# A change to a kernel

A Trainium2 kernel in raw Bass. Each change is traced through the code before it is run; then its result is given, and at the end why.

## The inputs

From the reference program:

~~~python
D_MODEL = 1024
BATCH = 1
SEQ = 256
DEPTH = 2
HEAD_DIM = 64
MOBA_HEADS = D_MODEL // (2 * HEAD_DIM)
MOBA_BLOCK = 256
MOBA_TOPK = 3
NSA_HEADS = D_MODEL // (2 * HEAD_DIM)
NSA_KV_GROUPS = 2
NSA_HEADS_PER_GROUP = NSA_HEADS // NSA_KV_GROUPS
NSA_CMP_BLOCK = 32
NSA_CMP_STRIDE = 16
NSA_CMP_HIDDEN = 256
NSA_SLC_BLOCK = 64
NSA_TOPN = 16
NSA_WINDOW = 512
NSA_FORCE_SCORE = 1e6
FOX_HEADS = D_MODEL // HEAD_DIM
D_FF = 4 * D_MODEL
REL_BUCKETS = 32
REL_MAX_DISTANCE = 1024
QUERY_BLOCK = 128
SEQ_ALIGN = MOBA_BLOCK
RMS_EPS = 1e-5
NEG_INF = -1e30
MOBA_W = MOBA_HEADS * HEAD_DIM
NSA_W = NSA_HEADS * HEAD_DIM
NSA_KV_W = NSA_KV_GROUPS * HEAD_DIM
EVEN_SPLITS = (MOBA_W, MOBA_W, MOBA_W, NSA_W) + (NSA_KV_W,) * 6 + (3 * NSA_HEADS,)
EVEN_IN = sum(EVEN_SPLITS)
FOX_W = FOX_HEADS * HEAD_DIM
ODD_SPLITS = (FOX_W, FOX_W, FOX_W, FOX_HEADS)
ODD_IN = sum(ODD_SPLITS)
N_BIAS_HEADS = MOBA_HEADS + NSA_HEADS
DEPTH_2 = 1
D_MIX = D_MODEL
D_POOL = D_MIX // 2
Q_BLOCK = 128
def setup_inputs(seed=0):
    out = dict(first_inputs(seed))
    for name, value in second_inputs(seed + 1).items():
        if name != "x":
            out[name + "_2"] = value
    return out
def setup_inputs(seed=0):
    import zlib
    import numpy as np
    out = dict(_drawn_inputs(seed))
    spreads = {}
    factors = {'mix_norm': 5.207,
     'cmp_pos_k': 8.0,
     'final_norm': 2.842,
     'b_ada_2': 2.908,
     'g_ffn1_2': 7.293,
     'g_mix_2': 4.866,
     'pool_scale_2': 6.509,
     'g_ffn2_2': 7.564}
    for name, (base, spread) in spreads.items():
        noise = np.random.default_rng([zlib.crc32(name.encode()), seed]).standard_normal(out[name].shape)
        drawn = base * np.exp(spread * noise) if base else spread * noise
        out[name] = jnp.asarray(drawn.astype(out[name].dtype))
    for name, factor in factors.items():
        out[name] = (out[name] * factor).astype(out[name].dtype)
    return out
~~~

## The kernel

This version passes the check below. Parts that the changes do not touch are left out, as marked.

~~~python
from contextlib import ExitStack
from functools import partial
import numpy as np
import concourse.bass as bass
from concourse import mybir
F32 = mybir.dt.float32
F32R = mybir.dt.float32r
ALU = mybir.AluOpType
ACT = mybir.ActivationFunctionType
AX_X = mybir.AxisListType.X
P = 128
T = 256
TT = T // P
D = 1024
KT = D // P
HD = 64
HEADS = 8
UNIT = 2048
HALF = UNIT // 2
RING = 4
FF1 = 4096 // T
FF2 = 2816 // T
N_CMP = 15
V1W = 792
BIG = 1e30
SW = 384
REL = 2 * P + T - 1
N_ADA = 9 * KT
ADA_BUFS = 3
# ... lines 30 to 35 left out
FIRST = {}
N_UNITS = 0
# ... lines 38 to 47 stand in the diff
PAIR = 3 * HD
NSA_V = 4 * PAIR
VW = {"even": NSA_V + HD + 4 * 2 * HD, "fox": 8 * PAIR, "dil": 4 * PAIR}
BANK_A = (0, 1, 3, 6)
BANK_B = (4, 7, 2, 5)
# ... lines 53 to 58 left out
        self.tag, self.j, self.u, self.part, self.parts = tag, j, u, part, parts
# ... lines 60 to 65 left out
    scored, turned = [], []
    for tag, j, parts, length in units:
        for part in range(2 if tag.startswith("out") and j == 2 else parts):
# ... lines 69 to 87 left out
def close_tiles(ticks, first, tiles_before=0):
# ... lines 89 to 128 left out
def build(nc, stream, ada, cols, x, c_row, rel_table, rel_pick, dil_bias, pool_mat, b_forget, final_norm, g_final, out):
    ctx = ExitStack()
    with ctx:
        base = [-(-nc.sbuf_base // 64) * 64]
        def place(name, shape, dt=F32, at=None):
            size = -(-int(np.prod(shape[1:])) * 4 // 64) * 64
            if at is None:
                at = base[0]
                base[0] += size
            return nc.alloc_sbuf_tensor_at(name, list(shape), dt, offset=at)
        def sem(name):
            return ctx.enter_context(nc.semaphore(name))
        raw_at = base[0]
        raw = place("raw", [P, RING, UNIT])
        w_lo = place("w_lo", [P, RING, UNIT], F32R, at=raw_at)
        w_hi = place("w_hi", [P, RING, UNIT], F32R)
        a_hi = place("a_hi", [P, KT, T], F32R)
        a_lo = place("a_lo", [P, KT, T], F32R)
# ... lines 147 to 153 left out
        TILE = 2 * T * 4
# ... lines 155 to 166 left out
        pooledT = place("pooledT", [P, 4, T], at=kl_at + 6 * TILE)
        V_at = base[0]
        V_all = place("V_all", [P, 2 * TT * VW["fox"]], F32R)
# ... lines 170 to 176 stand in the diff
        dil_b = place("dil_b", [P, HEADS, T], at=bias_at)
        row = place("row", [P, D], at=bias_at + 2 * D * 4)
        gate_row = place("gate_row", [P, D], at=bias_at + 3 * D * 4)
        soft_at = base[0]
        logit = place("logit", [P, 2, SW])
        prob = place("prob", [P, 4, SW])
        probT_hi = place("probT_hi", [P, 2, SW], F32R)
# ... lines 184 to 190 stand in the diff
        cum = place("cum", [16, T], at=soft_at + 4 * T * 4)
        wf_hi = place("wf_hi", [P, KT, 16], F32R, at=soft_at + 5 * T * 4)
        wf_lo = place("wf_lo", [P, KT, 16], F32R, at=soft_at + 5 * T * 4 + KT * 64)
# ... lines 194 to 205 left out
        stat = place("stat", [P, 16, 2])
        fin = place("fin", [P, TT, 16])
        modc = place("modc", [P, N_ADA])
        gainc = place("gainc", [P, 3 * KT])
# ... lines 210 to 221 left out
        def pc_(name, n, k=0):
            return par[:, COLS[name] + k:COLS[name] + k + n]
        ident = pc_("ident", P)
# ... lines 225 to 227 left out
        ps = [ctx.enter_context(nc.psum_tensor(f"bank{i}", [P, 512], F32)) for i in range(8)]
# ... lines 229 to 235 left out
        raw_landed = [sem(f"raw_landed{i}") for i in range(RING)]
        first_landed = [sem("first_landed0"), sem("first_landed1")]
        hi_ready = sem("hi_ready")
# ... lines 239 to 245 stand in the diff
        inv_ready = sem("inv_ready")
        h_final = sem("h_final")
        sums_done = sem("sums_done")
        rows_scaled = sem("rows_scaled")
        bank_turned = sem("bank_turned")
        act_high = sem("act_high")
        act_split = sem("act_split")
# ... lines 253 to 301 left out
        rows_shifted = sem("rows_shifted")
# ... lines 303 to 310 left out
        c_landed = sem("c_landed")
        silu_ready = sem("silu_ready")
        ada_landed = [sem(f"ada_landed{i}") for i in range(ADA_BUFS)]
        ada_done = sem("ada_done")
        gain_ready = sem("gain_ready")
# ... lines 316 to 318 left out
        row_landed = sem("row_landed")
# ... lines 320 to 373 left out
        NORMS = ["mix0", "mlp0", "mix1", "mlp1", "gf1", "gmix", "gf2", "last"]
        NORM = {n: 2 * i for i, n in enumerate(NORMS)}
        TURN = {n: 8 * i for i, n in enumerate(NORMS)}
        TURN_BANKS = {n: (BANK_B if "mix" in n else BANK_A,) * 2 for n in NORMS}
        TURN_BANKS["gf1"] = (BANK_B, BANK_A)
        EPS = {n: (1e-5 if n in ("mix0", "mlp0", "mix1", "mlp1") else 1e-6) for n in NORM}
        EPS_FINAL = 1e-5
# ... lines 381 to 398 stand in the diff
            sp.dma_start(h[:, 0, :], x[0:P, :]).then_inc(x_landed[0], 16)
            for part in range(2):
                part_ = slice(HALF * part, HALF * part + HALF)
                sp.dma_start(raw[:, 0, part_], stream[0][:, part_]).then_inc(first_landed[part], 16)
# ... lines 403 to 413 left out
        def wait_raw(engine, u, part):
            if u == 0:
                engine.wait_ge(first_landed[part], 16)
            else:
                engine.wait_ge(raw_landed[u % RING], 16 * (u // RING + (u % RING != 0)))
        @block.gpsimd
        def _(pool):
# ... lines 421 to 432 left out
            def scale(first, last):
                for i in range(first, last):
                    pool.wait_ge(weight_ready, i + 1)
                    for t, lo, hi in ((1, 0, 256), (0, 256, 384)):
# ... lines 437 to 448 stand in the diff
            pool.dma_start(bfor[:, :], b_forget).then_inc(bfor_landed, 16)
            pool.wait_ge(pool_step, 1)
            zeros(slice(0, 6), 0)
# ... lines 452 to 454 left out
            pool.dma_start(rel_band[:, :, :], bass.AP(rel_dram, 0, [[1, P], [REL + 1, 16], [1, T]])).then_inc(rel_landed, 16)
# ... lines 456 to 465 stand in the diff
            pool.dma_start(cum_dram[:, :], cum[:, :]).then_inc(cum_stored, 16)
# ... lines 467 to 485 stand in the diff
            steps = [0]
            def chain(ins):
                steps[0] += 1
                ins.then_inc(act_step, 1)
# ... lines 490 to 495 stand in the diff
                    part_ = slice(HALF * part, HALF * part + HALF)
                    nc.scalar.activation(w_hi[:, u % RING, part_], raw[:, u % RING, part_], ACT.Copy).then_inc(hi_ready, 1)
                    halves[0] += 1
# ... lines 499 to 514 stand in the diff
            def sums_of_squares(name, t):
                n = NORMS.index(name)
                if t == 0:
                    nc.scalar.activation(stat[:, 10, :], stat[:, 9, :], ACT.Sqrt)
                for k in range(2):
                    if name == "mix0":
# ... lines 521 to 532 stand in the diff
                    nc.scalar.activation(stat[:, 3, t:t + 1], stat[:, 2, t:t + 1], ACT.Sqrt).then_inc(root_ready, 1)
                else:
                    nc.scalar.activation(fin[:, t, 10:12], fin[:, t, 4:6], ACT.Sqrt).then_inc(root_ready, 1)
            def turned(name, t, gain, shift=None):
# ... lines 537 to 571 stand in the diff
                if keys:
                    act.wait_ge(zeros_ready, 4 if key[0] == "qk_fox" else 2)
                two = k_two if keys else q_two
                for b in range(2):
                    src = ps[bank][HD * b:HD * b + HD, :].rearrange("p (a b) -> p a b", a=2)
# ... lines 577 to 622 left out
            def begin(name, gates=None):
# ... lines 624 to 638 left out
                for n, bank in enumerate(HIDDEN_BANKS[name]):
                    act.wait_ge(hid_turned, 2 * BEGIN[name] + 2)
                    nc.scalar.activation(hid_hi[:, n, :], ps[bank][:, :], ACT.Copy).then_inc(act_feat, 1)
# ... lines 642 to 647 stand in the diff
                    if kind == "F":
# ... lines 649 to 659 left out
            def silu_of_c(n):
                act.wait_ge(c_landed, 16 * n)
                nc.scalar.activation(silu_row[:, :], silu_row[:, :], ACT.Silu).then_inc(silu_ready, 1)
# ... lines 663 to 678 left out
            def even_extras(tick):
# ... lines 680 to 708 left out
                if tick.at("km0", 0, 0):
# ... lines 710 to 712 left out
                    nc.scalar.activation(vcmp[0:15, :, :], ps[7][0:15, 256:384], ACT.Copy).then_inc(vcmp_ready, 1)
                for where, chunks in ((("km0", 0, 1), (0, 1)), (("km1", 0, 0), (2, 3))):
                    if tick.at(*where):
                        for c in chunks:
                            act.wait_ge(cprobsT, c + 1)
                            nc.scalar.activation(pcT[c][0:15, :, :], ps[(7, 2)[c % 2]][0:15, :].rearrange("p (a b) -> p a b", a=2),
# ... lines 719 to 725 stand in the diff
            def fox_extras(tick):
                if tick.at("v_fox", 3, 0):
# ... lines 728 to 732 left out
                if tick.at("qk_fox", 0, 1):
# ... lines 734 to 742 stand in the diff
            advance(FIRST["uv_dil"] + 4)
            def dil_extras(tick):
                if tick.at("uv_dil", 2, 1):
# ... lines 746 to 756 left out
                if tick.at("qk_dil", 1, 1):
                    for c in range(2):
                        act.wait_ge(y_done, c + 1)
                        for k in range(2):
                            m = 2 * c + k
                            ins = nc.scalar.activation(q_two[:, 4 + m, 0, :], ps[(7, 2)[c]][:, k * T:(k + 1) * T],
# ... lines 763 to 768 stand in the diff
                squares("last", t)
        @block.vector
        def _(dve):
            steps = [0]
            def chain(ins):
                steps[0] += 1
                ins.then_inc(dve_step, 1)
# ... lines 776 to 784 stand in the diff
                    halves[0] += 1
# ... lines 786 to 795 stand in the diff
            def add(name, sums, gate, t, k):
                if (t, k) == (1, 1):
                    dve.wait_ge(unit_used, FIRST[sums] + dict(PHASES)[sums])
                else:
                    dve.wait_ge(sums_done, SUMS[sums] + 2 * t + k + 1)
                half = slice(512 * k, 512 * k + 512)
                to = h[:, t, half]
                bank = (BANK_B if sums.startswith("out") else BANK_A)[2 * t + k]
                if gate is None:
                    nc.vector.tensor_tensor(to, ps[bank][:, :], to, ALU.add).then_inc(h_ready, 1)
                else:
                    chain(nc.vector.tensor_tensor(tok[:, t, half], ps[bank][:, :], gate[:, half], ALU.mult))
                    nc.vector.tensor_tensor(to, to, tok[:, t, half], ALU.add).then_inc(h_ready, 1)
            def inverse_root(name, t):
                n = NORM[name]
                dve.wait_ge(sumsq, squares_before(name, t) + 2)
                nc.vector.tensor_scalar(stat[:, 2, t:t + 1], stat[:, 0, t:t + 1], stat[:, 1, t:t + 1], EPS[name],
                                        ALU.add, ALU.add).then_inc(mean_ready, 1)
                dve.wait_ge(root_ready, n + t + 1)
                v, y, b = stat[:, 2, t:t + 1], stat[:, 5, t:t + 1], stat[:, 6, t:t + 1]
# ... lines 816 to 833 stand in the diff
                                               op0=ALU.mult, op1=ALU.add).then_inc(mean_ready, 1)
                dve.wait_ge(root_ready, NORM["gf1"] + t + 1)
                v, y, b = f[:, 4:6], f[:, 6:8], f[:, 8:10]
# ... lines 837 to 863 stand in the diff
                            ins = nc.vector.scalar_tensor_tensor(
                                out=a_lo[:, kt, ts], in0=ps[TURN_BANKS[name][t][c]][:, (kt % 2) * P:(kt % 2 + 1) * P],
                                scalar=gain[:, kt:kt + 1], in1=a_hi[:, kt, ts].bitcast(F32), op0=ALU.mult, op1=ALU.subtract)
                    ins.then_inc(act_split, 1)
            def norm_turn(name, sums, gain, shift=None, gate=None):
# ... lines 869 to 899 stand in the diff
                for b in range(2):
                    dve.wait_ge(feat_hi, 2 * STACK_NO[key] + b + 1)
                    rows_ = slice(HD * b, HD * b + HD)
                    src = ps[bank][rows_, :].rearrange("p (a b) -> p a b", a=2)
# ... lines 904 to 916 left out
            def mixer(kind, ticks, extras):
                prev = None
                for tick in ticks:
# ... lines 920 to 947 left out
                    if prev is not None:
                        for n in prev.closed:
                            m, bank, c0 = TILES[kind][n]
                            dve.wait_ge(tile_hi, TILES_BEFORE[kind] + (n | 1 if kind == "even" and n < 4 else n) + 1)
                            nc.vector.tensor_tensor(q_two[:, m, 1, :], ps[bank][:, c0:c0 + T], q_two[:, m, 0, :].bitcast(F32),
                                                    ALU.subtract).then_inc(tile_split, 1)
                    prev = tick
            def hidden_part(x, slot):
                dve.wait_ge(hid_ready, x * 3 + 1)
                nc.vector.tensor_copy(hid_hi[:, slot, :], hid_f[:, :]).then_inc(hid_ready, 1)
# ... lines 958 to 963 stand in the diff
                nc.vector.tensor_tensor_reduce(part, part, silu_row[:, :], 1.0, 0.0, ALU.mult, ALU.add,
                                               modc[:, p:p + 1]).then_inc(ada_done, 1)
            def begin(name, gated=False):
# ... lines 967 to 973 left out
                for n, bank in enumerate(HIDDEN_BANKS[name]):
                    dve.wait_ge(act_feat, act_feat_before[name] + n + 1)
                    nc.vector.tensor_tensor(hid_lo[:, n, :], ps[bank][:, :], hid_hi[:, n, :].bitcast(F32), ALU.subtract).then_inc(hid_ready, 3)
# ... lines 977 to 983 stand in the diff
                    if kind == "F":
# ... lines 985 to 987 left out
                        if j >= 3:
                            dve.wait_ge(unit_used, u0 + MLP_ORDER.index(("R", j - 3)) + 1)
# ... lines 990 to 997 stand in the diff
                for n, (kind, j) in enumerate(GLU_ORDER[:-1]):
                    if n >= 2:
                        advance(u0 + n + 3)
                    if kind == "U":
# ... lines 1002 to 1005 left out
                        if j >= 3:
                            dve.wait_ge(unit_used, u0 + GLU_ORDER.index(("D", j - 3)) + 1)
# ... lines 1008 to 1024 stand in the diff
            nc.vector.tensor_copy(ident_r[:, :], ident)
            nc.vector.tensor_copy(tri_r[:, :], pc_("tri", P)).then_inc(const_ready, 1)
# ... lines 1027 to 1078 left out
                        chain(nc.vector.tensor_scalar(w0[:, t, :], w0[:, t, :], pc_("row_ok", 1, t), None, ALU.mult))
# ... lines 1080 to 1105 left out
                    dve.wait_ge(cum_landed, 16)
# ... lines 1107 to 1123 stand in the diff
                if tick.at("qk_dil", 0, 1):
# ... lines 1125 to 1139 left out
            glu("glu1")
            dve.wait_ge(row_landed, 32)
# ... lines 1142 to 1152 stand in the diff
            add("last", "glu1", gate_row, 1, 0)
# ... lines 1154 to 1160 left out
        def _(pe):
            def three(dst, l_hi, l_lo, r_hi, r_lo, start, stop):
                nc.tensor.matmul(dst, l_hi, r_lo, start=start, stop=False)
# ... lines 1164 to 1170 stand in the diff
                n = KT // max(parts, 2)
                for first in range(KT * part // parts, KT * (part + 1) // parts, n):
                    if first % 4 == 0:
                        wait_weights(u, first // 4)
                    for nt in range(2):
                        for k in range(first, first + n):
                            cols_ = slice(nt * P, nt * P + P)
# ... lines 1178 to 1201 left out
            def row_part(u, banks, l_hi, l_lo, width, start, stop, part, parts, by_rows=False, sums=False, opening=False):
# ... lines 1203 to 1213 left out
                for k, t, n in order[8 * part // parts:8 * (part + 1) // parts]:
# ... lines 1215 to 1220 left out
                    if sums and k == 1 and (t, n) != (1, 1):
                        ins.then_inc(sums_done, 1)
# ... lines 1223 to 1235 stand in the diff
                    for part in (0, 1):
# ... lines 1237 to 1516 left out
                    out_part("fox", tick.j, tick.part)
# ... lines 1518 to 1524 stand in the diff
                if tick.at("uv_dil", 2, 0):
                    pe.wait_ge(act_split, TURN["gmix"] + 8)
# ... lines 1527 to 1544 left out
            def dil_unit(tick):
# ... lines 1546 to 1549 left out
                else:
# ... lines 1551 to 1556 stand in the diff
# ... lines 1557 to 1570 left out
    tri = np.where(q[:, None] < q[None, :], BIG, 0.0).astype(f)
# ... lines 1572 to 1582 left out
    row_ok = (np.arange(T) >= 31).astype(f).reshape(TT, P).T
    return rel_pick, tri, dil, pool, row_ok
def lay_out(a):
# ... lines 1586 to 1622 left out
    def col(v):
        return v.reshape(-1, P).T
    rel_pick, tri, dil, pool, row_ok = shape_constants()
# ... lines 1626 to 1632 stand in the diff
    assert cols.shape == (P, N_COLS)
# ... lines 1634 to 1648 left out
~~~

## The check

Each version is built for the chip and then run in the instruction-level simulator with its race detector on. The run must end, and the outputs must be finite and agree with the reference within bounds. A version can fail by a data race, a semaphore race, a deadlock, NaN or inf, wrong values, a read of memory that it has not written, or a refusal by the build. The simulator fills memory that was never written with NaN and refuses most reads of bytes that still belong to an earlier tile.

## Change 1, to the kernel above

~~~diff
--- before.py
+++ after.py
@@ -38,10 +38,14 @@
 for _name, _n in PHASES:
     FIRST[_name] = N_UNITS
     N_UNITS += _n
+POOL_HALVES = sorted([2 * FIRST[_name] + 3 for _name in ("mlp0", "v_fox", "mlp1", "glu0", "uv_dil", "glu1")]
+                     + [2 * FIRST[_name] + 2 for _name in ("glu0", "uv_dil", "glu1")])
+def round_count(half):
+    return half + 1 - sum(v <= half for v in POOL_HALVES)
 COLS = {}
 N_COLS = 0
 for _name, _n in [("ident", P), ("mix0", 8), ("mlp0", 8), ("mix1", 8), ("mlp1", 8), ("gf1", 8), ("gmix", 8), ("gf2", 8),
-                  ("pool_scale", 4), ("pos", 32), ("row_ok", 2), ("b_ada", N_ADA), ("tri", P), ("cmp_w2", 256),
+                  ("final", 8), ("pool_scale", 4), ("pos", 32), ("row_ok", 2), ("b_ada", N_ADA), ("tri", P), ("cmp_w2", 256),
                   ("w_pool", 512), ("w_forget", 128)]:
     COLS[_name] = N_COLS
     N_COLS += _n
@@ -170,7 +174,6 @@
         tok = place("tok", [P, TT, D], at=V_at)
         ada_raw = place("ada_raw", [P, ADA_BUFS, D], at=V_at + 2 * D * 4)
         silu_row = place("silu_row", [P, D], at=V_at + (2 + ADA_BUFS) * D * 4)
-        tokn = place("tokn", [P, TT, D], at=V_at + 2 * D * 4)
         bias_at = base[0]
         rel_band = place("rel_band", [P, 16, T])
         cum_row = place("cum_row", [P, 16, T], at=bias_at)
@@ -184,7 +187,7 @@
         probT_lo = place("probT_lo", [P, 2, SW], F32R)
         hid_act = place("hid_act", [P, 3, 2 * T], at=soft_at)
         hid_f = place("hid_f", [P, 2 * T], at=soft_at + 3 * TILE)
-        shifted = place("shifted", [P, 2, 2, P], at=soft_at)
+        shifted = place("shifted", [P, 4, 2, P], at=soft_at + 4 * TILE)
         rpick = place("rpick", [33, REL], at=soft_at)
         rrow = place("rrow", [16, REL], at=soft_at + 2048)
         fz = place("fz", [16, 4, T], at=soft_at)
@@ -239,7 +242,11 @@
         lo_ready = sem("lo_ready")
         unit_used = sem("unit_used")
         h_ready = sem("h_ready")
-        hr_ready = sem("hr_ready")
+        gain_squared = sem("gain_squared")
+        weighed = sem("weighed")
+        rows_scaled_act = sem("rows_scaled_act")
+        pool_hi = sem("pool_hi")
+        lo_pool = sem("lo_pool")
         sumsq = sem("sumsq")
         mean_ready = sem("mean_ready")
         root_ready = sem("root_ready")
@@ -381,18 +388,19 @@
         SHIFTS = {"gf1": 0, "gmix": 4, "gf2": 8}
         SUMS = {n: 3 * i for i, n in enumerate(["out_even", "mlp0", "out_fox", "mlp1", "glu0", "out_dil", "glu1"])}
         def squares_before(name, t):
-            n = NORMS.index(name)
-            return 4 * n + 2 * t + (4 if n > NORMS.index("gf1") else (2 * t if name == "gf1" else 0))
+            return 4 * NORMS.index(name) + 2 * t
         act_feat_before = {"mlp0": 0, "mlp1": FF1, "glu0": 2 * FF1, "glu1": 2 * FF1 + FF2}
         BEGIN = {"mlp0": 0, "mlp1": 1, "glu0": 2, "glu1": 3}
         BEGIN_BANKS = (4, 7)
         HIDDEN_BANKS = {"mlp0": (2, 5), "mlp1": (2, 5), "glu0": (0,), "glu1": (0,)}
         MLP_BANKS = (7, 5, 4)
         GLU_BANKS = ((4, 7), (2, 5))
-        ADA_HALF = N_ADA // 2
+        ADA_OF = {"mlp0": (0, 30), "mlp1": (30, 48), "glu0": (48, N_ADA)}
         def ada_pieces(name, j):
-            first = 0 if name == "mlp0" else ADA_HALF
-            return range(first + ADA_HALF * (j - 2) // (FF1 - 2), first + ADA_HALF * (j - 1) // (FF1 - 2))
+            if name not in ADA_OF:
+                return range(0)
+            (first, last), j0, n = ADA_OF[name], *((1, FF2 - 1) if name == "glu0" else (2, FF1 - 2))
+            return range(first + (last - first) * (j - j0) // n, first + (last - first) * (j - j0 + 1) // n)
         block = ctx.enter_context(nc.Block())
         @block.sync
         def _(sp):
@@ -437,12 +445,25 @@
                         p_ = prob[:, i % 4, lo:hi]
                         ins = pool.tensor_scalar(p_, p_, wgt[:, 2 * i + t:2 * i + t + 1], 1.0, ALU.mult, ALU.mult)
                     ins.then_inc(probs_scaled, 1)
-            def modulation_weights(first):
-                pool.dma_start(silu_row[:, :], c_row.partition_broadcast(P)).then_inc(c_landed, 16)
-                for p in range(first, first + ADA_HALF):
+            def modulation_weights(first, last):
+                for p in range(first, last):
                     if p >= ADA_BUFS:
                         pool.wait_ge(ada_done, p - ADA_BUFS + 1)
                     pool.dma_start(ada_raw[:, p % ADA_BUFS, :], ada[p]).then_inc(ada_landed[p % ADA_BUFS], 16)
+            def silu_input():
+                pool.dma_start(silu_row[:, :], c_row.partition_broadcast(P)).then_inc(c_landed, 16)
+            def round_second(name):
+                u = FIRST[name] + 1
+                for part in range(2):
+                    if 2 * u + part in POOL_HALVES:
+                        n = POOL_HALVES.index(2 * u + part)
+                        part_ = slice(HALF * part, HALF * part + HALF)
+                        wait_raw(pool, u, part)
+                        pool.tensor_copy(w_hi[:, u % RING, part_], raw[:, u % RING, part_]).then_inc(pool_hi, 1)
+                        pool.wait_ge(pool_hi, n + 1)
+                        pool.tensor_tensor(w_lo[:, u % RING, part_], raw[:, u % RING, part_], w_hi[:, u % RING, part_].bitcast(F32),
+                                           ALU.subtract).then_inc(lo_pool, 1)
+                pool.wait_ge(lo_pool, n + 1)
             pool.memset(relt[32:33, :], 1.0).then_inc(pool_step, 1)
             pool.dma_start(relt[0:32, :], rel_table).then_inc(pick_landed, 16)
             pool.dma_start(rpick[:, :], rel_pick).then_inc(pick_landed, 16)
@@ -456,10 +477,13 @@
             pool.wait_ge(bank_turned, TURN["mix0"] + 8)
             pads("even")
             scale(*EVEN)
+            round_second("mlp0")
             pool.wait_ge(bank_turned, TURN["mlp0"] + 8)
             zeros(slice(6, 8), 2)
-            modulation_weights(0)
-            pool.wait_ge(ada_done, ADA_HALF)
+            silu_input()
+            modulation_weights(*ADA_OF["mlp0"])
+            round_second("v_fox")
+            pool.wait_ge(ada_done, ADA_OF["mlp0"][1])
             pool.wait_ge(bank_turned, TURN["mix1"] + 8)
             pads("fox")
             pool.wait_ge(cum_ready, 1)
@@ -467,19 +491,24 @@
             pool.wait_ge(cum_stored, 16)
             pool.dma_start(cum_row[:, :, :], bass.AP(cum_dram, 0, [[0, P], [T, 16], [1, T]])).then_inc(cum_landed, 16)
             scale(*FOX)
+            round_second("mlp1")
             pool.wait_ge(bank_turned, TURN["mlp1"] + 8)
+            silu_input()
             pool.dma_start(row[:, :], final_norm.partition_broadcast(P)).then_inc(row_landed, 16)
-            modulation_weights(ADA_HALF)
+            pool.wait_ge(row_landed, 16)
+            pool.tensor_tensor(gate_row[:, :], row[:, :], row[:, :], ALU.mult).then_inc(gain_squared, 1)
+            modulation_weights(ADA_OF["mlp1"][0], ADA_OF["mlp1"][1] + ADA_BUFS)
             pool.dma_start(dil_b[:, :, :], dil_bias).then_inc(dil_landed, 16)
             pool.dma_start(poolm[:, :, :, :], pool_mat).then_inc(dil_landed, 16)
-            for t in range(TT):
-                pool.wait_ge(inv_ready, t + 1)
-                pool.tensor_scalar(h[:, t, :], tok[:, t, :], fin[:, t, 9:10], fin[:, t, 7:8], ALU.mult, ALU.mult).then_inc(h_final, 1)
-            pool.wait_ge(hr_ready, 4)
+            round_second("glu0")
+            modulation_weights(ADA_OF["mlp1"][1] + ADA_BUFS, N_ADA)
+            pool.wait_ge(h_final, 4)
             pool.dma_start(row[:, :], g_final.partition_broadcast(P)).then_inc(row_landed, 16)
+            round_second("uv_dil")
             pool.wait_ge(bank_turned, TURN["gmix"] + 8)
             pads("dil")
             scale(*DIL)
+            round_second("glu1")
         PADS = {"even": 8, "fox": 12, "dil": 16}
         @block.scalar
         def _(act):
@@ -490,6 +519,8 @@
                 act.wait_ge(act_step, steps[0])
             halves = [0]
             def round_half():
+                if halves[0] in POOL_HALVES:
+                    halves[0] += 1
                 if halves[0] < 2 * N_UNITS:
                     u, part = halves[0] // 2, halves[0] % 2
                     wait_raw(act, u, part)
@@ -499,16 +530,12 @@
             def advance(upto):
                 while halves[0] < 2 * min(upto, N_UNITS):
                     u = halves[0] // 2
-                    if halves[0] % 2:
+                    if halves[0] % 2 or halves[0] in POOL_HALVES:
                         round_half()
                         continue
                     wait_raw(act, u, 1)
                     nc.scalar.activation(w_hi[:, u % RING, :], raw[:, u % RING, :], ACT.Copy).then_inc(hi_ready, 2)
                     halves[0] += 2
-            def square(name, t, k, src, accum, junk):
-                half = slice(512 * k, 512 * k + 512)
-                nc.scalar.activation(junk[:, t, half], src[:, t, half], ACT.Square, scale=1.0 / 32,
-                                     accum_out=accum).then_inc(sumsq, 1)
             def squares(name, t):
                 sums_of_squares(name, t)
                 root(name, t)
@@ -521,12 +548,9 @@
                         act.wait_ge(x_landed[t], 16)
                     else:
                         act.wait_ge(h_ready, 4 * (n - 1) + 2 * t + k + 1)
-                    if name != "gf1":
-                        square(name, t, k, h, stat[:, k, t:t + 1], tok)
-                    else:
-                        square(name, t, k, h, fin[:, t, k:k + 1], tokn)
-                        act.wait_ge(hr_ready, 2 * t + k + 1)
-                        square(name, t, k, tok, fin[:, t, 2 + k:3 + k], silu_row[:, :].unsqueeze(1).to_broadcast([P, TT, D]))
+                    half = slice(512 * k, 512 * k + 512)
+                    accum = fin[:, t, k:k + 1] if name == "gf1" else stat[:, k, t:t + 1]
+                    nc.scalar.activation(tok[:, t, half], h[:, t, half], ACT.Square, scale=1.0 / 32, accum_out=accum).then_inc(sumsq, 1)
             def root(name, t):
                 act.wait_ge(mean_ready, 2 * NORMS.index(name) + t + 1)
                 if name != "gf1":
@@ -537,35 +561,39 @@
                 m = TURN[name] + 4 * t
                 ts = slice(t * P, (t + 1) * P)
                 for c in range(4):
-                    if shift is None or c % 2 == 0:
-                        act.wait_ge(bank_turned, m + c + 1)
-                    if shift is not None and c % 2 == 0:
-                        act.wait_ge(act_split, m + c - 1)
                     if shift is not None and c % 2:
                         act.wait_ge(rows_shifted, SHIFTS[name] + 2 * t + c // 2 + 1)
+                    else:
+                        act.wait_ge(bank_turned, m + c + 1)
+                    if shift is not None and t == 1 and c % 2 == 0:
+                        act.wait_ge(act_split, m - 4 + c + 1)
                     for k in range(2):
                         kt = 2 * c + k
                         src = ps[TURN_BANKS[name][t][c]][:, k * P:(k + 1) * P]
                         if shift is None:
                             ins = nc.scalar.activation(a_hi[:, kt, ts], src, ACT.Identity, scale=gain[:, kt:kt + 1])
                         elif c % 2 == 0:
-                            ins = nc.scalar.activation(shifted[:, c % 2, k, :], src, ACT.Identity,
+                            ins = nc.scalar.activation(shifted[:, c, k, :], src, ACT.Identity,
                                                        bias=shift[:, kt:kt + 1], scale=gain[:, kt:kt + 1])
                     if shift is not None:
                         if c % 2 == 0:
                             chain(ins)
-                        ins = nc.scalar.activation(a_hi[:, 2 * c:2 * c + 2, ts], shifted[:, c % 2, :, :], ACT.Copy)
+                        ins = nc.scalar.activation(a_hi[:, 2 * c:2 * c + 2, ts], shifted[:, c, :, :], ACT.Copy)
                     ins.then_inc(act_high, 1)
+            def scale(name):
+                act.wait_ge(inv_ready, NORM[name] + 1)
+                inv = fin[:, 0, 12:13] if name == "gf1" else stat[:, 7, 0:1]
+                for k in range(2):
+                    half = slice(512 * k, 512 * k + 512)
+                    nc.scalar.activation(tok[:, 0, half], h[:, 0, half], ACT.Copy, scale=inv).then_inc(rows_scaled_act, 1)
             def norm_turn(name, gain, shift=None):
                 for t in range(TT):
                     squares(name, t)
                     if t == 0:
-                        round_half()
-                        if name == "gf1":
+                        if shift is None:
                             round_half()
+                        scale(name)
                     turned(name, t, gain, shift)
-                    if t == 0 and name != "gf1":
-                        round_half()
             def stack(key):
                 bank, keys, tile = STACKS[key]
                 act.wait_ge(unit_used, FIRST[key[0]] + key[1] + 1)
@@ -642,6 +670,7 @@
             def mlp(name):
                 u0 = FIRST[name]
                 begin(name)
+                silu_of_c(1 if name == "mlp0" else 2)
                 for n, (kind, j) in enumerate(MLP_ORDER[:-1]):
                     if n >= 2:
                         advance(u0 + n + 3)
@@ -719,7 +748,6 @@
                                                  ACT.Copy).then_inc(cprobsT_sb, 1)
             mixer("even", EVEN_TICKS, even_extras)
             norm_turn("mlp0", pc_("mlp0", KT))
-            silu_of_c(1)
             mlp("mlp0")
             norm_turn("mix1", pc_("mix1", KT))
             advance(FIRST["v_fox"] + 4)
@@ -734,9 +762,8 @@
                     values("fox", (2, 3))
             mixer("fox", FOX_TICKS, fox_extras)
             norm_turn("mlp1", pc_("mlp1", KT))
-            silu_of_c(2)
             mlp("mlp1")
-            act.wait_ge(gain_ready, 3)
+            act.wait_ge(gain_ready, 2)
             norm_turn("gf1", gainc[:, 0:KT], modc[:, 0:KT])
             glu("glu0", 0)
             norm_turn("gmix", gainc[:, KT:2 * KT], modc[:, 3 * KT:4 * KT])
@@ -763,6 +790,7 @@
                                                        ACT.Identity, scale=pc_("pool_scale", 1, m))
                         ins.then_inc(y_hi, 1)
             mixer("dil", DIL_TICKS, dil_extras)
+            act.wait_ge(gain_ready, 3)
             norm_turn("gf2", gainc[:, 2 * KT:3 * KT], modc[:, 6 * KT:7 * KT])
             glu("glu1", 2)
             for t in range(TT):
@@ -776,9 +804,11 @@
                 dve.wait_ge(dve_step, steps[0])
             halves = [0]
             def rest_half():
+                if halves[0] in POOL_HALVES:
+                    halves[0] += 1
                 if halves[0] < 2 * N_UNITS:
                     u, part = halves[0] // 2, halves[0] % 2
-                    dve.wait_ge(hi_ready, halves[0] + 1)
+                    dve.wait_ge(hi_ready, round_count(halves[0]))
                     part_ = slice(HALF * part, HALF * part + HALF)
                     nc.vector.tensor_tensor(w_lo[:, u % RING, part_], raw[:, u % RING, part_], w_hi[:, u % RING, part_].bitcast(F32),
                                             ALU.subtract).then_inc(lo_ready, 1)
@@ -786,10 +816,10 @@
             def advance(upto):
                 while halves[0] < 2 * min(upto, N_UNITS):
                     u = halves[0] // 2
-                    if halves[0] % 2:
+                    if halves[0] % 2 or halves[0] in POOL_HALVES:
                         rest_half()
                         continue
-                    dve.wait_ge(hi_ready, 2 * u + 2)
+                    dve.wait_ge(hi_ready, round_count(2 * u + 1))
                     nc.vector.tensor_tensor(w_lo[:, u % RING, :], raw[:, u % RING, :], w_hi[:, u % RING, :].bitcast(F32),
                                             ALU.subtract).then_inc(lo_ready, 2)
                     halves[0] += 2
@@ -816,18 +846,21 @@
                 chain(nc.vector.reciprocal(y, stat[:, 3, t:t + 1]))
                 chain(nc.vector.scalar_tensor_tensor(out=b, in0=v, scalar=y, in1=y, op0=ALU.mult, op1=ALU.mult))
                 chain(nc.vector.tensor_scalar(b, b, -0.5, 1.5, ALU.mult, ALU.add))
-            def scale(t):
-                y, b = stat[:, 5, t:t + 1], stat[:, 6, t:t + 1]
+                nc.vector.tensor_tensor(stat[:, 7, t:t + 1], y, b, ALU.mult).then_inc(inv_ready, 1)
+            def scale(name, t):
+                dve.wait_ge(inv_ready, NORM[name] + t + 1)
+                inv = fin[:, t, 12:13] if name == "gf1" else stat[:, 7, t:t + 1]
                 for k in range(2):
                     half = slice(512 * k, 512 * k + 512)
-                    nc.vector.tensor_scalar(tok[:, t, half], h[:, t, half], b, y, ALU.mult, ALU.mult).then_inc(rows_scaled, 1)
-            def gained(t, k):
+                    nc.vector.tensor_scalar(tok[:, t, half], h[:, t, half], inv, None, ALU.mult).then_inc(rows_scaled, 1)
+            def weigh(t, k):
                 half = slice(512 * k, 512 * k + 512)
-                dve.wait_ge(h_ready, 4 * (NORMS.index("gf1") - 1) + 2 * t + k + 1)
-                nc.vector.tensor_tensor(tok[:, t, half], h[:, t, half], row[:, half], ALU.mult).then_inc(hr_ready, 1)
+                dve.wait_ge(sumsq, squares_before("gf1", t) + k + 1)
+                nc.vector.tensor_tensor_reduce(tok[:, t, half], tok[:, t, half], gate_row[:, half], 1.0, 0.0, ALU.mult, ALU.add,
+                                               fin[:, t, 2 + k:3 + k]).then_inc(weighed, 1)
             def two_inverse_roots(t):
                 f = fin[:, t, :]
-                dve.wait_ge(sumsq, squares_before("gf1", t) + 4)
+                dve.wait_ge(weighed, 2 * t + 2)
                 chain(nc.vector.tensor_scalar(f[:, 5:6], f[:, 0:1], f[:, 1:2], EPS_FINAL, ALU.add, ALU.add))
                 chain(nc.vector.tensor_scalar(f[:, 6:7], f[:, 2:3], f[:, 3:4], None, ALU.add))
                 nc.vector.scalar_tensor_tensor(out=f[:, 4:5], in0=f[:, 5:6], scalar=EPS["gf1"], in1=f[:, 6:7],
@@ -837,27 +870,26 @@
                 chain(nc.vector.reciprocal(y, f[:, 10:12]))
                 chain(nc.vector.tensor_tensor(b, y, y, ALU.mult))
                 chain(nc.vector.tensor_tensor(b, b, v, ALU.mult))
-                nc.vector.tensor_scalar(b, b, -0.5, 1.5, ALU.mult, ALU.add).then_inc(inv_ready, 1)
-                dve.wait_ge(inv_ready, t + 1)
-            def scale_twice(t):
-                for k in range(2):
-                    half = slice(512 * k, 512 * k + 512)
-                    nc.vector.tensor_scalar(tokn[:, t, half], tok[:, t, half], fin[:, t, 8:9], fin[:, t, 6:7],
-                                            ALU.mult, ALU.mult).then_inc(rows_scaled, 1)
-            def turned(name, t, gain, shift=None):
+                chain(nc.vector.tensor_scalar(b, b, -0.5, 1.5, ALU.mult, ALU.add))
+                nc.vector.tensor_tensor(f[:, 12:14], y, b, ALU.mult).then_inc(inv_ready, 1)
+            def turned(name, t, gain, shift=None, chunks=(0, 1, 2, 3)):
                 m = TURN[name] + 4 * t
                 ts = slice(t * P, (t + 1) * P)
-                for c in range(4):
-                    if shift is not None and c % 2:
+                if shift is not None and chunks[0] == 0:
+                    for c in (1, 3):
                         dve.wait_ge(bank_turned, m + c + 1)
-                        dve.wait_ge(act_split, m + (2 if c == 3 else 0))
+                        if t == 1:
+                            dve.wait_ge(act_split, m - 4 + c + 1)
                         for kt in (2 * c, 2 * c + 1):
-                            ins = nc.vector.tensor_scalar(shifted[:, 1, kt % 2, :], ps[TURN_BANKS[name][t][c]][:, (kt % 2) * P:(kt % 2 + 1) * P],
+                            ins = nc.vector.tensor_scalar(shifted[:, c, kt % 2, :], ps[TURN_BANKS[name][t][c]][:, (kt % 2) * P:(kt % 2 + 1) * P],
                                                           gain[:, kt:kt + 1], shift[:, kt:kt + 1], ALU.mult, ALU.add)
                         ins.then_inc(rows_shifted, 1)
+                for c in chunks:
                     dve.wait_ge(act_high, m + c + 1)
                     if shift is not None:
-                        ins = nc.vector.tensor_tensor(a_lo[:, 2 * c:2 * c + 2, ts], shifted[:, c % 2, :, :],
+                        if c % 2:
+                            dve.wait_ge(rows_shifted, SHIFTS[name] + 2 * t + c // 2 + 1)
+                        ins = nc.vector.tensor_tensor(a_lo[:, 2 * c:2 * c + 2, ts], shifted[:, c, :, :],
                                                       a_hi[:, 2 * c:2 * c + 2, ts].bitcast(F32), ALU.subtract)
                     else:
                         for kt in (2 * c, 2 * c + 1):
@@ -869,31 +901,25 @@
                 fused = name == "gf1"
                 for k in range(2):
                     add(name, sums, gate, 0, k)
-                    if fused:
-                        gained(0, k)
                 if fused:
+                    weigh(0, 0)
+                    weigh(0, 1)
                     two_inverse_roots(0)
-                    scale_twice(0)
                 else:
                     inverse_root(name, 0)
-                    scale(0)
+                if shift is None:
+                    rest_half()
                 add(name, sums, gate, 1, 0)
+                turned(name, 0, gain, shift, (0, 1))
+                add(name, sums, gate, 1, 1)
+                turned(name, 0, gain, shift, (2, 3))
                 if fused:
-                    rest_half()
-                    gained(1, 0)
-                    turned(name, 0, gain, shift)
-                    add(name, sums, gate, 1, 1)
-                    gained(1, 1)
-                    rest_half()
+                    weigh(1, 0)
+                    weigh(1, 1)
                     two_inverse_roots(1)
-                    scale_twice(1)
                 else:
-                    turned(name, 0, gain, shift)
-                    rest_half()
-                    add(name, sums, gate, 1, 1)
-                    rest_half()
                     inverse_root(name, 1)
-                    scale(1)
+                scale(name, 1)
                 turned(name, 1, gain, shift)
             def stack(key):
                 bank, keys, tile = STACKS[key]
@@ -958,6 +984,22 @@
                 dve.wait_ge(hid_ready, x * 3 + 2)
                 nc.vector.tensor_tensor(hid_lo[:, slot, :], hid_f[:, :], hid_hi[:, slot, :].bitcast(F32),
                                         ALU.subtract).then_inc(hid_ready, 1)
+            def last_norm(t):
+                for k in range(2):
+                    half = slice(512 * k, 512 * k + 512)
+                    nc.vector.scalar_tensor_tensor(out=h[:, t, half], in0=h[:, t, half], scalar=fin[:, t, 13:14], in1=row[:, half],
+                                                   op0=ALU.mult, op1=ALU.mult).then_inc(h_final, 1)
+            def gains(names):
+                for name in names:
+                    j = ("gf1", "gmix", "gf2").index(name)
+                    g = gainc[:, KT * j:KT * j + KT]
+                    cols_ = slice(3 * j * KT, 3 * j * KT + 3 * KT)
+                    dve.wait_ge(ada_done, 3 * j * KT + 3 * KT)
+                    chain(nc.vector.tensor_tensor(modc[:, cols_], modc[:, cols_], pc_("b_ada", 3 * KT, 3 * j * KT), ALU.add))
+                    chain(nc.vector.tensor_scalar(g, modc[:, 3 * j * KT + KT:3 * j * KT + 2 * KT], 1.0, None, ALU.add))
+                    if name == "gf1":
+                        chain(nc.vector.tensor_tensor(g, g, pc_("final", KT), ALU.mult))
+                    nc.vector.tensor_tensor(g, g, pc_(name, KT), ALU.mult).then_inc(gain_ready, 1)
             def modulation_column(p):
                 dve.wait_ge(ada_landed[p % ADA_BUFS], 16 * (p // ADA_BUFS + 1))
                 part = ada_raw[:, p % ADA_BUFS, :]
@@ -977,7 +1019,6 @@
             def mlp(name):
                 u0, x0 = FIRST[name], act_feat_before[name]
                 begin(name)
-                dve.wait_ge(silu_ready, 1 if name == "mlp0" else 2)
                 for n, (kind, j) in enumerate(MLP_ORDER[:-1]):
                     if n >= 2:
                         advance(u0 + n + 3)
@@ -990,8 +1031,12 @@
                         src = hid_act[:, j % 3, :]
                         nc.vector.tensor_tensor(hid_f[:, :], src, src, ALU.mult).then_inc(hid_ready, 1)
                         hidden_part(x, j % 3)
+                        if j == 2:
+                            dve.wait_ge(silu_ready, 1 if name == "mlp0" else 2)
                         for p in ada_pieces(name, j):
                             modulation_column(p)
+                        if (name, j) == ("mlp1", FF1 - 1):
+                            gains(("gf1", "gmix"))
             def glu(name):
                 u0, x0 = FIRST[name], act_feat_before[name]
                 begin(name, True)
@@ -1008,17 +1053,23 @@
                         nc.vector.tensor_tensor(hid_f[:, :], hid_act[:, j % 3, :], ps[GLU_BANKS[j % 2][1]][:, :],
                                                 ALU.mult).then_inc(hid_ready, 1)
                         hidden_part(x, j % 3)
+                        for p in ada_pieces(name, j):
+                            modulation_column(p)
+                        if (name, j) == ("glu0", FF2 - 1):
+                            gains(("gf2",))
+                        if name == "glu0" and j in (2, 4):
+                            last_norm(j // 2 - 1)
             nc.vector.memset(kc[:, :, :, 15:16].bitcast(F32), 0.0)
             chain(nc.vector.memset(stat[:, 9, :], 1.0))
             inverse_root("mix0", 0)
-            scale(0)
+            scale("mix0", 0)
             rest_half()
             rest_half()
             dve.wait_ge(norms_landed, 16)
             turned("mix0", 0, pc_("mix0", KT))
             rest_half()
             inverse_root("mix0", 1)
-            scale(1)
+            scale("mix0", 1)
             rest_half()
             turned("mix0", 1, pc_("mix0", KT))
             dve.wait_ge(par_landed, 16)
@@ -1107,17 +1158,12 @@
             mixer("fox", FOX_TICKS, fox_extras)
             norm_turn("mlp1", "out_fox", pc_("mlp1", KT))
             mlp("mlp1")
-            dve.wait_ge(ada_done, N_ADA)
-            chain(nc.vector.tensor_tensor(modc[:, :], modc[:, :], pc_("b_ada", N_ADA), ALU.add))
-            for j, name in enumerate(("gf1", "gmix", "gf2")):
-                g = gainc[:, KT * j:KT * j + KT]
-                chain(nc.vector.tensor_scalar(g, modc[:, 3 * j * KT + KT:3 * j * KT + 2 * KT], 1.0, None, ALU.add))
-                nc.vector.tensor_tensor(g, g, pc_(name, KT), ALU.mult).then_inc(gain_ready, 1)
             dve.wait_ge(row_landed, 16)
+            dve.wait_ge(gain_squared, 1)
             norm_turn("gf1", "mlp1", gainc[:, 0:KT], modc[:, 0:KT])
             glu("glu0")
             dve.wait_ge(gate_taken, 2)
-            dve.wait_ge(h_final, 2)
+            dve.wait_ge(h_final, 4)
             norm_turn("gmix", "glu0", gainc[:, KT:2 * KT], modc[:, 3 * KT:4 * KT], gate_row)
             advance(FIRST["uv_dil"] + 4)
             def dil_extras(tick):
@@ -1142,11 +1188,11 @@
             dve.wait_ge(gate_taken, 6)
             def scale_out(t, k):
                 half = slice(512 * k, 512 * k + 512)
-                nc.vector.scalar_tensor_tensor(out=tok[:, t, half], in0=h[:, t, half], scalar=fin[:, t, 0:1], in1=row[:, half],
+                nc.vector.scalar_tensor_tensor(out=tok[:, t, half], in0=h[:, t, half], scalar=stat[:, 7, t:t + 1], in1=row[:, half],
                                                op0=ALU.mult, op1=ALU.mult).then_inc(out_ready, 1)
             def last_root(t):
                 inverse_root("last", t)
-                chain(nc.vector.tensor_tensor(fin[:, t, 0:1], stat[:, 5, t:t + 1], stat[:, 6, t:t + 1], ALU.mult))
+                dve.wait_ge(inv_ready, NORM["last"] + t + 1)
             add("last", "glu1", gate_row, 0, 0)
             add("last", "glu1", gate_row, 0, 1)
             last_root(0)
@@ -1164,7 +1210,10 @@
                 nc.tensor.matmul(dst, l_lo, r_hi, start=False, stop=False)
                 return nc.tensor.matmul(dst, l_hi, r_hi, start=False, stop=stop)
             def wait_weights(u, part):
-                pe.wait_ge(lo_ready, 2 * u + part + 1)
+                if 2 * u + part in POOL_HALVES:
+                    pe.wait_ge(lo_pool, POOL_HALVES.index(2 * u + part) + 1)
+                else:
+                    pe.wait_ge(lo_ready, round_count(2 * u + part))
             def feature_part(u, bank, part, parts):
                 wh = w_hi[:, u % RING, :].rearrange("p (k c) -> p k c", k=KT)
                 wl = w_lo[:, u % RING, :].rearrange("p (k c) -> p k c", k=KT)
@@ -1223,13 +1272,15 @@
                 if part == parts - 1:
                     ins.then_inc(unit_used, 1)
             def turn_rows(name, t):
-                src = tokn if name == "gf1" else tok
+                n = NORMS.index(name)
                 for c in range(4):
-                    if c % 2 == 0:
-                        pe.wait_ge(rows_scaled, TURN[name] // 2 + 2 * t + c // 2 + 1)
+                    if c % 2 == 0 and t == 0 and n > 0:
+                        pe.wait_ge(rows_scaled_act, 2 * (n - 1) + c // 2 + 1)
+                    elif c % 2 == 0:
+                        pe.wait_ge(rows_scaled, (2 * t if n == 0 else 2 + 2 * n) + c // 2 + 1)
                     for k in range(2):
                         kt = 2 * c + k
-                        ins = nc.tensor.transpose(ps[TURN_BANKS[name][t][c]][:, k * P:(k + 1) * P], src[:, t, kt * P:(kt + 1) * P], ident)
+                        ins = nc.tensor.transpose(ps[TURN_BANKS[name][t][c]][:, k * P:(k + 1) * P], tok[:, t, kt * P:(kt + 1) * P], ident)
                     ins.then_inc(bank_turned, 1)
             def end_stage(name, parts):
                 for n in (0, 1):
@@ -1518,7 +1569,7 @@
             mixer("fox", FOX_TICKS, FOX[0], fox_extras, fox_unit)
             end_mixer("fox", "mlp1")
             mlp("mlp1", "gf1")
-            pe.wait_ge(gain_ready, 3)
+            pe.wait_ge(gain_ready, 2)
             glu("glu0", "gmix", 0)
             begin_values("gmix", lambda j, part: value_part("gmix", "uv_dil", j, part, 4))
             def dil_extras(tick):
@@ -1551,6 +1602,7 @@
                     out_part("dil", tick.j, tick.part)
             mixer("dil", DIL_TICKS, DIL[0], dil_extras, dil_unit)
             end_mixer("dil", "gf2")
+            pe.wait_ge(gain_ready, 3)
             glu("glu1", "last", 2)
 def rel_buckets(d):
     n = np.maximum(d, 0)
@@ -1626,7 +1678,7 @@
     w2s = np.stack([a[n][0].reshape(2, P, HD) for n in ("cmp_k_w2", "cmp_v_w2")]).transpose(2, 0, 1, 3).reshape(P, 256)
     cols = np.concatenate([
         np.eye(P, dtype=np.float32), col(a["mix_norm"][0]), col(a["mlp_norm"][0]), col(a["mix_norm"][1]), col(a["mlp_norm"][1]),
-        col(a["g_ffn1_2"][0]), col(a["g_mix_2"][0]), col(a["g_ffn2_2"][0]), col(a["pool_scale_2"][0]),
+        col(a["g_ffn1_2"][0]), col(a["g_mix_2"][0]), col(a["g_ffn2_2"][0]), col(a["final_norm"]), col(a["pool_scale_2"][0]),
         col(a["cmp_pos_k"][0].reshape(-1)), col(a["cmp_pos_v"][0].reshape(-1)), row_ok, col(a["b_ada_2"][0]), tri, w2s,
         a["w_pool_2"][0].transpose(1, 0, 2).reshape(P, 512),
         wo[:, 3072:3088].reshape(KT, P, 16).transpose(1, 0, 2).reshape(P, 128)], axis=1)
~~~

### Trace

1. Hunks in order.
 - `POOL_HALVES` and `round_count` are added, and `COLS` gains "final" (8 columns).
 - `tokn` is removed; `shifted` grows to [P,4,2,P] at soft_at + 4*TILE.
 - `hr_ready` is replaced by `gain_squared`, `weighed`, `rows_scaled_act`, `pool_hi` and `lo_pool`.
 - `squares_before` becomes uniform; `ada_pieces` splits 30/18/24 over mlp0, mlp1 and glu0.
 - Pool gains `round_second` and squares `row` into `gate_row`; its final h scaling goes.
 - ACT skips pool halves, squares into `tok`, turns through four `shifted` chunks, and scales t=0 rows.
 - DVE skips pool halves, gains `weigh`, a product in stat 7 / fin 12:14, chunked `turned`, `last_norm` and `gains`.
 - PE waits through `lo_pool` or `round_count`, and `turn_rows` waits on two semaphores.
 - The host adds `col(a["final_norm"])`.

2. Columns. "final" sits after "gf2" and before "pool_scale" in `COLS`; the host puts `final_norm` after `g_ffn2_2` and before `pool_scale_2`. Both are 8 wide, so the offsets agree.

3. Space of `shifted`. TILE = 2048. `hid_act` covers 0..6144 of soft and `hid_f` 6144..8192. `shifted` takes 4*2*128*4 = 4096 bytes, so 8192..12288. The printed soft tensors total 3072 + 6144 + 3072 + 3072 = 15360 bytes, so it fits and lies clear of the hidden tiles. It overlaps `prob` and `probT_hi`, which belong to the mixers before and after.

4. Sums. `squares_before(n,t)` = 4n + 2t, with two `sumsq` increments per (name, t). gf1 has index 4: `weigh(0,0)` waits for 17 and `weigh(0,1)` for 18. ACT's increments up to gf1 t=0 are 16 + 2. These match. `weigh` then increments `weighed`, and `two_inverse_roots` waits for 2t+2. That closes.

5. Row scaling counts. ACT makes two `rows_scaled_act` increments per norm, called from `norm_turn` for mlp0 (n=1) to gf2 (n=6). PE waits for 2(n-1) + c//2 + 1, giving 1 and 2 for mlp0 and 11 and 12 for gf2. DVE makes four increments for mix0 and two for each later norm. PE at t=1 of mlp0 waits for 2 + 2 + 1 = 5, the first after four. Both agree.

6. Modulation. mlp0 carries columns 0..29, mlp1 30..47, glu0 48..71. gf1 and gmix need `ada_done` 24 and 48, both reached at mlp1's j=15; gf2 needs 72, reached at glu0's j=10. Pool issues 30..50 first, and piece 50 needs `ada_done` 48, reached in mlp1 before the dil loads. The waits can be met.

7. `POOL_HALVES` by hand. Let F = FIRST["glu0"], so its second unit is F+1 with halves 2F+2 and 2F+3. The first list gives 2F+3, the second list gives 2F+2. Both are pool halves. For mlp0, v_fox and mlp1 only 2F+3 is one. Pool's `round_second("glu0")` tests both parts, so it copies both into `w_hi` and subtracts both into `w_lo`.

8. Does ACT leave both halves alone? At the last trip of mlp1, n = 30 and `advance(u0 + 33)` is called. mlp1 has 32 units (twice FF1 = 16), so u0 + 33 = F + 1 and the loop stops at halves[0] = 2F+2. `norm_turn("gf1", ...)` has a shift, so its `if shift is None: round_half()` does nothing. The next call that rounds finds 2F+2. The lines of `begin` are left out, but the printed helpers decide either way:
 `if halves[0] in POOL_HALVES: halves[0] += 1`
 This is an `if`, taken once. halves[0] becomes 2F+3, which is also in `POOL_HALVES` but is not tested again. The body then computes u = F+1, part = 1, calls `wait_raw(act, u, 1)` and writes `w_hi[:, u % RING, part_]`, incrementing `hi_ready`. `advance` reaches the same body, since 2F+2 in `POOL_HALVES` sends it to `round_half`.

9. Could another arrival step over 2F+3? halves[0] rises by 1 or by 2 from an even, non-pool value. From 2F the two-step lands on 2F+2; from 2F+1 a single step lands there too. Every path meets 2F+2 and then executes 2F+3. The printed `advance(FIRST["uv_dil"] + 4)` shows the same for uv_dil. For the three phases with one pool half the single skip is right: 2F+3 goes to 2F+4, a normal half.

10. What orders ACT's write of part 1 of unit F+1 against Pool's? Inside `round_second` Pool waits on `wait_raw(pool, u, part)` and its own `pool_hi` before its writes; inside `round_half` ACT waits only on `wait_raw`. Both write the same HALF columns of `w_hi` slot (F+1)%4. Inside these helpers no semaphore links the two writes. The Trainium skill's architecture page says engines run in parallel and synchronise only through semaphores, so unless a wait in the left-out lines of `begin` orders them, this is a write-write race. Pool's in-place subtraction into `w_lo`, which aliases `raw`, would then also race with ACT's read of `raw`.

11. DVE has the same single skip. Its `rest_half` at 2F+2 moves to 2F+3 and waits for `round_count(2F+3)` = 2F + 4 - 5 = 2F - 1. `round_count(2F+1)` = 2F + 2 - 3 = 2F - 1 as well. The wait was therefore already met by the previous unit, and DVE may read `w_hi` of the half before ACT has written it. It also overwrites `raw` in place, as Pool does.

12. Later effect: ACT's `hi_ready` and DVE's `lo_ready` each run one ahead of `round_count` after glu0. Later waits pass one half early, so PE may read `w_lo` of a half still being written. Subtracting twice in place would also spoil the low part. No wait becomes unreachable by this, since the counts are only larger.

13. Weighing. The other counts traced close; steps 8 to 11 leave a double owner of half 2F+3 at glu0, repeated at uv_dil and glu1. It is present on every schedule. Unordered access to `w_hi` and `raw`/`w_lo` is met before any wrong output can be compared, and nothing blocks first. The forecast is a data race among ACT, Pool and DVE at the second unit of glu0.

Verdict before the run: it fails with a data race (chance of passing: 7 in 100).

### Result

The version read memory that it had not written, or went out of bounds.

~~~text
RuntimeError: Attempt to read data for sbuf tensor raw_49 (id: 6) accessed memory that's potentially conflicting with
  - w_lo_50 (line 142, 
~~~

## Trying a fix

Steps 8 and 11 found this: the single `if` in `round_half` and `rest_half` leaves 2F+3 double-owned. The message, cut after line 142, reports a read of `raw_49` where `w_lo_50` has its bytes. Both helpers must skip whole runs, covering `glu0`, `uv_dil` and `glu1`.

~~~diff
--- before.py
+++ after.py
@@ -520,5 +520,5 @@
             halves = [0]
             def round_half():
-                if halves[0] in POOL_HALVES:
+                while halves[0] in POOL_HALVES:
                     halves[0] += 1
                 if halves[0] < 2 * N_UNITS:
@@ -805,5 +805,5 @@
             halves = [0]
             def rest_half():
-                if halves[0] in POOL_HALVES:
+                while halves[0] in POOL_HALVES:
                     halves[0] += 1
                 if halves[0] < 2 * N_UNITS:
~~~

With `while`, both helpers go from 2F+2 to 2F+4, so Pool alone owns the second unit, and `hi_ready` and `lo_ready` agree with `round_count` again. `advance` called at 2F+2 now rounds half 2F+4, which is wanted by the printed `advance(FIRST["uv_dil"] + 4)`. The left-out lines of `begin` could ask for less. The main risk is a second fault, hidden so far, in the new norm or Pool ordering. Chance of passing: 77 in 100.

The patched version passed the check.

The pass confirms the single skip as the fault, though the cut message does not show which engine or which half made the refused read; the patched version was not run on a chip. The patch cures it, adds no wait and gives up no part of the change. The risk named over the left-out `begin` did not show. In `advance` the two-half step could still cover an odd pool half if it started at the even half before it; for v_fox the printed `norm_turn` rounds that even half singly.

## Why change 1 failed

Each half must be rounded once and by one owner, because `w_lo` is placed `at=raw_at` and the subtraction destroys `raw`. The check refuses most reads of bytes that another tensor now owns. Before the change ACT rounded every half and DVE subtracted behind `hi_ready`, so nobody read `raw` after it.

A chip would be harmed (not run): by the code, ACT could put the rounding residue into `w_hi` in place of the high part, or race with Pool, since only semaphores order engines, and DVE and Pool would both subtract in place on the same half.

The trace in hindsight. Steps 7 to 11 found the cause; step 13 chose the wrong class. It ranked "Unordered access to `w_hi` and `raw`/`w_lo`" as a data race and never asked what the stated check does when `raw` is read after `w_lo` was written at the same address. `place("w_lo", ..., at=raw_at)`, together with the refusal of bytes that belong to another tile, pointed to the class of memory reads that the result reports.

Step 9's "the single skip is right" leaves one thing to show: `advance` at an even half whose successor is a pool half takes the full unit. For v_fox the printed `round_half()` in `norm_turn` avoids that; for mlp0 and mlp1 the arrival rests on left-out mixer lines, and the patched version passed with that step as it stands.

Step 12's counts running one ahead are a consequence of the same skip, and the patched version does not have them. Step 6 says that `ada_done` 24 and 48 are both reached at mlp1's j=15. Only 48 is: mlp0 already carries 30 columns and passes 24 at its j=13. The wait is met either way.

To carry over. When work items move to another engine, run the old engines' skip code over two adjacent moved items and over a combined step that spans one. If the work is in place through an aliased tensor, expect the ownership check to object to the second reader, possibly before a race is reported.
